# A change to a kernel

A Trainium2 kernel in raw Bass. Each change is traced through the code before it is run; then its result is given, and at the end why.

## The inputs

From the reference program:

~~~python
D_MODEL = 1024
BATCH = 1
SEQ = 256
DEPTH = 2
GRID_W = 64
CTX_LEN = 256
ATTN_HEADS = 4
ATTN_HEAD_DIM = 64
ATTN_V_DIM = 2 * ATTN_HEAD_DIM
ATTN_WIDTH = ATTN_HEADS * ATTN_V_DIM
CONV_WIDTH = D_MODEL // 4
CONV_K = 3
POOL_WIDTH = D_MODEL // 4
POOL_WINDOWS = (2, 4, 8, 16)
POOL_GROUPS = len(POOL_WINDOWS)
POOL_GROUP_DIM = POOL_WIDTH // POOL_GROUPS
MIX_WIDTH = ATTN_WIDTH + CONV_WIDTH + POOL_WIDTH
D_FF = 2816
ROPE_BASE = 10000.0
Q_BLOCK = 128
N_MOD = 9
EPS = 1e-6
COL_SIZES = (ATTN_WIDTH, ATTN_WIDTH, ATTN_WIDTH, CONV_WIDTH, CONV_WIDTH, CONV_WIDTH, POOL_WIDTH)
COL_SPLITS = tuple(int(v) for v in np.cumsum(COL_SIZES)[:-1])
IN_COLS = sum(COL_SIZES)
kernel_name = "hymba_diffattn_conv_pool_macaron_dit"
_drawn_inputs = setup_inputs
def setup_inputs(seed: int = 0) -> dict:
    key = jax.random.key(seed)
    ks = jax.random.split(key, 20)
    def n(k, shape, s):
        return jax.random.normal(k, shape, jnp.float32) * s
    return {
        "x": n(ks[0], (BATCH, SEQ, D_MODEL), 1.0),
        "c": n(ks[1], (BATCH, D_MODEL), 1.0),
        "ctx": n(ks[2], (BATCH, CTX_LEN, D_MODEL), 1.0),
        "c_ctx": n(ks[3], (D_MODEL,), 1.0),
        "norm_w": 1.0 + n(ks[4], (DEPTH, 3, D_MODEL), 0.1),
        "w_mod": n(ks[5], (DEPTH, D_MODEL, N_MOD * D_MODEL), 0.5 * D_MODEL ** -0.5),
        "b_mod": n(ks[6], (DEPTH, N_MOD * D_MODEL), 0.02),
        "ffn1_w_gu": n(ks[7], (DEPTH, D_MODEL, 2 * D_FF), D_MODEL ** -0.5),
        "ffn1_w_down": n(ks[8], (DEPTH, D_FF, D_MODEL), D_FF ** -0.5),
        "ffn2_w_gu": n(ks[9], (DEPTH, D_MODEL, 2 * D_FF), D_MODEL ** -0.5),
        "ffn2_w_down": n(ks[10], (DEPTH, D_FF, D_MODEL), D_FF ** -0.5),
        "w_in": n(ks[11], (DEPTH, D_MODEL, IN_COLS), D_MODEL ** -0.5),
        "w_out": n(ks[12], (DEPTH, MIX_WIDTH, D_MODEL), MIX_WIDTH ** -0.5),
        "q_norm_w": 1.0 + n(ks[13], (DEPTH, ATTN_HEAD_DIM), 0.1),
        "k_norm_w": 1.0 + n(ks[14], (DEPTH, ATTN_HEAD_DIM), 0.1),
        "lambda_qk": n(ks[15], (DEPTH, 4, ATTN_HEAD_DIM), 0.1),
        "subln_w": 1.0 + n(ks[16], (DEPTH, ATTN_V_DIM), 0.1),
        "conv_w": n(ks[17], (DEPTH, CONV_K, CONV_WIDTH), CONV_K ** -0.5),
        "pool_w": n(ks[18], (DEPTH, POOL_GROUPS, POOL_GROUP_DIM, POOL_GROUP_DIM), POOL_GROUP_DIM ** -0.5),
        "pool_scale": 1.0 + n(ks[19], (DEPTH, POOL_WIDTH), 0.1),
    }
def setup_inputs(seed=0):
    import zlib
    import numpy as np
    out = dict(_drawn_inputs(seed))
    spreads = {}
    factors = {'q_norm_w': 5.227, 'k_norm_w': 5.438, 'lambda_qk': 8.0, 'pool_scale': 3.214}
    for name, (base, spread) in spreads.items():
        noise = np.random.default_rng([zlib.crc32(name.encode()), seed]).standard_normal(out[name].shape)
        drawn = base * np.exp(spread * noise) if base else spread * noise
        out[name] = __import__('jax').numpy.asarray(drawn.astype(out[name].dtype))
    for name, factor in factors.items():
        out[name] = (out[name] * factor).astype(out[name].dtype)
    return out
~~~

## The kernel

This version passes the check below. Parts that the changes do not touch are left out, as marked.

~~~python
import math
from contextlib import ExitStack
import numpy as np
import concourse.bass as bass
from concourse import mybir
from concourse.alu_op_type import AluOpType as ALU
F32, F32R = mybir.dt.float32, mybir.dt.float32r
ACT = mybir.ActivationFunctionType
AX = mybir.AxisListType
P = 128
D = 1024
DC = D // P
S = 256
T = 2 * S
# ... lines 15 to 17 left out
H = 4
DH = 64
N_MOD = 9
# ... lines 21 to 46 left out
UC = HN // P * 2
# ... lines 48 to 51 left out
EARLY_MODS = 2
# ... lines 53 to 68 left out
for _name, _n in (("c", DC * 2), ("norm_w", DEPTH * 3 * DC * 2), ("b_mod", DEPTH * N_MOD * DC * 2),
                  ("eps", 1), ("sel", 2), ("ones", P),
                  ("qw", DEPTH), ("kw", DEPTH), ("subln", DEPTH), ("conv", DEPTH * 2 * 3),
                  ("pscale", DEPTH * 2),
                  ("cos", S), ("sin", S), ("rcnt", 2 * S), ("halves", P),
# ... lines 74 to 78 left out
NLAM = DEPTH * 4 * DH
def program(nc, wstream, wmod, cols, x_t, out):
    with ExitStack() as ctx:
        def sb(name, shape, dt=F32):
            return ctx.enter_context(nc.sbuf_tensor(name, shape, dt))
        def sem(name):
            return ctx.enter_context(nc.semaphore(name))
# ... lines 86 to 88 left out
        wlo = sb("wlo", [P, RING, TILES, P], F32R)
        whi = sb("whi", [P, SPL, TILES, P], F32R)
        h = sb("h", [P, DC, T])
        xh = sb("xh", [P, DC, T], F32R)
        xl = sb("xl", [P, DC, T], F32R)
        xh32 = xh[:, :, :].bitcast(F32)
        wm = sb("wm", [P, 2, 2, HN])
        K = sb("K", [P, NCOL])
        cs = sb("cs", [P, DC * 2])
        modc = sb("modc", [P, DEPTH * N_MOD, DC, 2])
        acol = sb("acol", [P, DEPTH * 3, DC, 2])
        gcol = sb("gcol", [P, DEPTH * 3, DC, 2])
        lamc = sb("lamc", [P, DEPTH, 8])
        qws = sb("qws", [P, 16])
        mrows = sb("mrows", [P, P])
        shared_a = sb("shared_a", [P, 3 * T])
# ... lines 105 to 107 left out
        shared_b = sb("shared_b", [P, 4 * T])
# ... lines 109 to 123 left out
        wm0_place = ExitStack()
        wm0 = wm0_place.enter_context(nc.sbuf_tensor("wm0", [P, DC, 2, 2 * HN], F32))
        wm0_rows = wm0_place.enter_context(nc.sbuf_tensor("wm0_rows", [P, 2, EARLY_MODS * P], F32))
        lamk = wm0_place.enter_context(nc.sbuf_tensor("lamk", [P, NLAM], F32))
        lamt = wm0_place.enter_context(nc.sbuf_tensor("lamt", [P, 2, DH], F32))
        wm0_place.close()
        kq = sb("kq", [P, 8, T])
        vt = sb("vt", [P, 4, T])
        cx = sb("cx", [P, 8, T])
        sqk = sb("sqk", [P, 2, T])
        lnk = sb("lnk", [P, T])
        rq = sb("rq", [P, 2, T])
        shf = sb("shf", [P, S])
        rot = sb("rot", [P, S])
        prob = sb("prob", [P, 2, 2, T])
        att = sb("att", [P, 3, T])
        difT = sb("difT", [P, 2, 4, P])
        of = sb("of", [P, 4, H, P])
        pad0 = sb("pad0", [P, 2, PW])
        pad1 = sb("pad1", [P, 2, PW])
        cu = sb("cu", [P, 2, 2, S + 2])
        cy = sb("cy", [P, 2, S])
        nmax = sb("nmax", [P, 2, 2, 2])
        lsum = sb("lsum", [P, 2, 2, 2])
# ... lines 148 to 153 stand in the diff
            assert i + n <= COLS[name][1]
            return K[:, a:a + n]
        cols_in = sem("cols_in")
        x_in = [sem(f"x_in{i}") for i in range(X_PARTS)]
        raw_in = [sem(f"raw_in{i}") for i in range(RING)]
        hi_done = sem("hi_done")
        lo_done = sem("lo_done")
        block_done = sem("block_done")
        wm_in = [sem(f"wm_in{i}") for i in range(2)]
        cs_done = sem("cs_done")
        cols2_in = sem("cols2_in")
        wm0_in = [sem(f"wm0_in{d}") for d in range(DC)]
        rows_zero = sem("rows_zero")
        rows_done = sem("rows_done")
        rows_out = sem("rows_out")
        start_turned = sem("start_turned")
        start_col = sem("start_col")
        wm_used = sem("wm_used")
        mod_acc = sem("mod_acc")
        mod_sum = sem("mod_sum")
        mod_rows = sem("mod_rows")
        mod_turned = sem("mod_turned")
        mod_col = sem("mod_col")
        part_done = sem("part_done")
        h_done = sem("h_done")
        sq_done = sem("sq_done")
        ssq_done = sem("ssq_done")
        stat_done = sem("stat_done")
        ln_done = sem("ln_done")
        rstd_done = sem("rstd_done")
        xt_done = sem("xt_done")
        xh_done = sem("xh_done")
        xl_done = sem("xl_done")
        silu_done = sem("silu_done")
        mul_done = sem("mul_done")
        ah_done = sem("ah_done")
        al_done = sem("al_done")
        evac = sem("evac")
        sqk_done = sem("sqk_done")
# ... lines 193 to 199 stand in the diff
        exp_done = sem("exp_done")
        dif_done = sem("dif_done")
        tr_done = sem("tr_done")
        difT_done = sem("difT_done")
        pv_done = sem("pv_done")
        of_done = sem("of_done")
        osq_done = sem("osq_done")
        ostat = sem("ostat")
        orstd = sem("orstd")
        oln = sem("oln")
        y_done = sem("y_done")
        ch_done = sem("ch_done")
        cl_done = sem("cl_done")
        os_done = sem("os_done")
        yh_done = sem("yh_done")
        yl_done = sem("yl_done")
        pads_zero = sem("pads_zero")
        x_free = sem("x_free")
        pooled_done = sem("pooled_done")
        pool_mm = sem("pool_mm")
        dve_step = sem("dve_step")
        lam_in = sem("lam_in")
        lam_red = sem("lam_red")
# ... lines 223 to 257 left out
        def units(l):
            whole = [(t, (hd,)) for t in range(2) for hd in range(H)]
            return whole + [(t, (hd, hd + 1)) for t in (2, 3) for hd in (0, 2)] if l == 0 else whole
        U0 = [0, 12]
        NU = [12, 8]
        ENDS = [(3, 7, 9, 11), (3, 7)]
        EV = [0, 20]
        def ntile(l):
            return T if l == 0 else S
        NT = [4, 2]
        TB = [0, 4]
        def stat_bank(b):
            return 6 + b % 2 if b < 6 else b - 6
# ... lines 271 to 302 left out
            sp.dma_start(lamk[:, :], cols[:, NCOL:NCOL + NLAM]).then_inc(lam_in, 16)
            load(4)
            for n in range(RING, NB):
                sp.wait_ge(block_done, n - RING + 1)
                load(n)
            for d in range(DC):
                sp.wait_ge(h_done, h_count(5, d, 0))
                sp.dma_start(out[d * P:(d + 1) * P, :], h[:, d, 0:S]).then_inc(out_sem, 16)
            sp.wait_ge(out_sem, 16 * DC)
        @block.gpsimd
        def _(pool):
            u0 = START_UNITS * PAIRS
            pool.wait_ge(wm0_in[DC - 1], 16)
            for c in range(2):
                pool.dma_start(wm[:, c, :, :].rearrange("p a n -> p (a n)"), wmod[u0 + c]).then_inc(wm_in[c], 16)
            def loads(a, b):
                with pool.Fori(a, b) as i:
                    for c in range(2):
                        pool.wait_ge(wm_used, i * 2 + (c - 1 - u0))
                        pool.dma_start(wm[:, c, :, :].rearrange("p a n -> p (a n)"),
                                       wmod[bass.ds(i * 2 + c, 1)].rearrange("a p n -> p (a n)"))\
                            .then_inc(wm_in[c], 16)
            def zeros(l):
                pool.wait_ge(evac, EV[l] + 1)
# ... lines 327 to 335 stand in the diff
                    pool.wait_ge(ch_done, 4 * l + k + 1)
                    pool.tensor_tensor(xl[:, c, 0:w], cx[:, c, 0:w], xh32[:, c, 0:w], ALU.subtract)\
# ... lines 338 to 348 stand in the diff
                act.wait_ge(raw_in[n % RING], 16 * (n // RING + 1))
                if n >= SPL:
                    act.wait_ge(block_done, n - SPL + 1)
                act.activation(whi[:, n % SPL, :, :].rearrange("p a b -> p (a b)"), raw[:, n % RING, :], ACT.Copy)\
                    .then_inc(hi_done, 1)
            def split_next(n):
                if n + SPL < NB:
                    split(n + SPL)
            def silu(f, j, n0, w):
                act.wait_ge(block_done, n0 + 2 * j + 2)
                if FC * f + j >= 2:
                    act.wait_ge(mul_done, FC * f + j - 1)
                act.activation(sil[:, j % 2, 0:w], ps[:, gu_bank(f, 2 * j), 0:w], ACT.Silu).then_inc(silu_done, 1)
            def hidden_high(f, j, w):
                act.wait_ge(mul_done, FC * f + j + 1)
                high = ah[:, j * T:j * T + w] if f < 3 else ah_last[:, j * w:(j + 1) * w]
                act.activation(high, af[:, j % 2, 0:w], ACT.Copy).then_inc(ah_done, 1)
            def ffn(l, st):
                f = 2 * l + (st == 2)
                n0 = PER_LAYER * l + (0 if st == 0 else FFN + MIX)
                m = 3 * l + st
                w = width(m)
                for j in range(FC):
                    split_next(n0 + 2 * j)
# ... lines 373 to 382 left out
                if f == 0:
                    act.wait_ge(lam_red, 1)
                    act.activation(lamc[:, :, 2:4], lamc[:, :, 0:2], ACT.Exp).then_inc(lam_exp, 1)
# ... lines 386 to 389 left out
            def high_last(d):
                act.wait_ge(h_done, h_count(4, d, 0))
                act.activation(xh_last[:, d, 0:S], h[:, d, 0:S], ACT.Identity, scale=acol[:, 5, d, 0:1]).then_inc(ha_hi, 1)
            def ffn_last():
# ... lines 394 to 396 left out
                for j in range(FC):
# ... lines 398 to 404 left out
                    act.activation(srow[:, j % 2, :, 0:1], ps[:, b:b + 2, S:S + 1], ACT.Copy).then_inc(srow_done, 1)
# ... lines 406 to 409 left out
                    act.activation(sil[:, j % 2, 0:w], gu_last[:, 0, :], ACT.Silu, bias=srow[:, j % 2, 0, 0:1])\
# ... lines 411 to 428 left out
            def root(m, s):
                a, g = slice(s * S, (s + 1) * S), 2 * m + s + 1
                act.wait_ge(stat_done, stat_count(m, s))
                act.activation(lnv[:, a], ps[:, STAT_BANK[m], a], ACT.Ln, bias=col("eps"), scale=1.0 / D)\
                    .then_inc(ln_done, 1)
                act.wait_ge(ln_done, g)
                act.activation(rstd[:, a], lnv[:, a], ACT.Exp, scale=-0.5).then_inc(rstd_done, 1)
            def high(m, s, d):
                l, st = divmod(m, 3)
                g = xstep(m, d, s)
                act.wait_ge(xt_done, g)
                act.activation(xh[:, d, s * S:(s + 1) * S], xt[:, (g - 1) % 4, :], ACT.Identity,
                               bias=modc[:, N_MOD * l + 3 * st, d, s:s + 1]).then_inc(xh_done, 1)
            def boundary(m, n):
                for d in range(JOINT, DC):
                    square(m, d, 0)
                split(n)
                root(m, 0)
                for d in range(DC):
                    high(m, 0, d)
                    if d == 2:
                        split(n + 1)
                    if d == 5:
                        split(n + 2)
                for d in range(JOINT, DC):
                    square(m, d, 1)
                split(n + 3)
                root(m, 1)
                for d in range(DC):
                    high(m, 1, d)
            def mixer(l):
# ... lines 460 to 466 stand in the diff
                        act.wait_ge(rq_done, qk)
                    act.activation(lnk[:, 0:wid(c)], ps[:, stat_bank(c), 0:wid(c)], ACT.Ln, bias=col("eps"),
# ... lines 469 to 481 stand in the diff
                        .then_inc(sqk_done, 1)
                    if b >= 1:
                        lnexp(b - 1)
                us = units(l)
                def unit_exp(k):
# ... lines 487 to 500 stand in the diff
                    u = U0[l] + k
                    act.wait_ge(tr_done, u + 1)
                    if u >= 2:
                        act.wait_ge(pv_done, u - 1)
                    act.activation(difT[:, u % 2, :, :], ps[:, 5, :].rearrange("p (a b) -> p a b", b=P), ACT.Copy)\
                        .then_inc(difT_done, 1)
                def conv_out(j):
                    act.wait_ge(block_done, n0 + CQ + j + 1)
                    act.activation(cx[:, C_SLOTS[j], 0:w], ps[:, 6 + j % 2, 0:w], ACT.Copy).then_inc(evac, 1)
                def tile_square(t):
                    g = TB[l] + t
                    act.wait_ge(of_done, g + 1)
                    if t >= 2:
                        act.wait_ge(ostat, g - 1)
                    act.activation(sqk[:, g % 2, :], of[:, t, :, :].rearrange("p h q -> p (h q)"), ACT.Square)\
                        .then_inc(osq_done, 1)
                def tile_rstd(t, p):
                    g = TB[l] + t
                    act.wait_ge(ostat, g + 1)
                    if t >= 1:
                        act.wait_ge(orstd, g)
                    else:
                        act.wait_ge(rq_done, 8 * (l + 1))
                    act.activation(lnk[:, :], ps[:, idle_bank(p), :], ACT.Ln, bias=col("eps"), scale=1.0 / P)\
                        .then_inc(oln, 1)
                    act.wait_ge(oln, g + 1)
# ... lines 527 to 533 stand in the diff
                    act.wait_ge(y_done, 4 * l + k + 1)
                    act.activation(xh[:, c, 0:w], cx[:, c, 0:w], ACT.Copy).then_inc(ch_done, 1)
                def tile_high(t):
                    act.wait_ge(os_done, TB[l] + t + 1)
                    act.activation(xh[:, 0:H, t * P:(t + 1) * P], of[:, t, :, :], ACT.Copy).then_inc(yh_done, 1)
                split_next(n0 + VQ)
                lnexp(QKB - 1)
                split_next(n0 + VQ + 1)
                unit_exp(0)
                split_next(n0 + VQ + 2)
                unit_exp(1)
                act.wait_ge(block_done, n0 + CQ)
                for t in sorted(range(4), key=value_copied):
                    act.activation(vt[:, t, :], ps[:, 4 + t, :], ACT.Copy).then_inc(evac, 1)
                split_next(n0 + VQ + 3)
                unit_exp(2)
                for p in range(1, STEPS):
                    if p % 2 == 0:
                        conv_out(p // 2 - 1)
                    if p - 1 < len(us):
                        unit_copy(p - 1)
                    for t, e in enumerate(ENDS[l]):
                        if p == e + 3:
                            tile_square(t)
# ... lines 558 to 572 left out
                for t in range(2, NT[l]):
# ... lines 574 to 580 left out
                else:
                    act.wait_ge(mod_col, UNITS)
                    act.activation(xh_last[:, :, S:XW], modc[:, N_MOD + 6, :, :], ACT.Copy).then_inc(shift_hi, 1)
# ... lines 584 to 588 left out
                    act.activation(lnv[:, 0:S], ps[:, STAT_BANK[m], 0:S], ACT.Ln, bias=col("eps"), scale=1.0 / D)\
                        .then_inc(ln_done, 1)
                    act.wait_ge(ln_done, 2 * m + 1)
                    act.activation(rstd_last, lnv[:, 0:S], ACT.Exp, scale=-0.5).then_inc(rstd_done, 1)
            act.wait_ge(cols_in, 16)
            act.activation(cs[:, :], col("c", 0, DC * 2), ACT.Silu).then_inc(cs_done, 1)
# ... lines 595 to 597 left out
            def start_rows(d):
# ... lines 599 to 601 left out
                act.activation(wm0_rows[:, d % 2, :], ps[:, ROWS_BANKS[d % 2], 0:EARLY_MODS * P], ACT.Copy)\
# ... lines 603 to 608 left out
            act.activation(lnv[:, :], ps[:, STAT_BANK[0], :], ACT.Ln, bias=col("eps"), scale=1.0 / D)\
                .then_inc(ln_done, 2)
            act.wait_ge(ln_done, 2)
            act.activation(rstd[:, :], lnv[:, :], ACT.Exp, scale=-0.5).then_inc(rstd_done, 2)
# ... lines 613 to 629 left out
            for l in range(DEPTH):
                ffn(l, 0)
                mixer(l)
# ... lines 633 to 636 left out
        def _(dve):
# ... lines 638 to 650 left out
            def mod_pair(u, p):
# ... lines 652 to 655 left out
                for r in range(2):
                    c = 2 * p + r
                    for v in range(2):
                        sc = cs[:, 2 * c + v:2 * c + v + 1]
                        src, acc = wm[:, p % 2, r, :], macc[:, v, :]
                        if c == 0:
                            ins = dve.tensor_scalar(acc, src, sc, None, ALU.mult)
                        else:
                            dve.wait_ge(mod_acc, base + 2 * c + v - 1)
                            ins = dve.scalar_tensor_tensor(acc, src, sc, acc, ALU.mult, ALU.add)
                        ins.then_inc(mod_acc, 1)
                dve.wait_ge(mod_acc, base + 4 * p + 4)
                dve.sem_inc(wm_used, 1)
# ... lines 669 to 671 left out
            def mod_columns(f):
# ... lines 673 to 675 left out
                bias = col("b_mod", u0 * UC, n * UC).rearrange("p (u j v) -> p u j v", u=n, v=2)
                flat = modc[:, :, :, :].rearrange("p a b c -> p (a b c)")[:, u0 * UC:(u0 + n) * UC]
                dve.tensor_tensor(flat.rearrange("p (u j v) -> p u j v", u=n, v=2), turned, bias, ALU.add)\
                    .then_inc(mod_col, n)
            def hidden(f, j, w):
                dve.wait_ge(silu_done, FC * f + j + 1)
                dve.tensor_tensor(af[:, j % 2, 0:w], sil[:, j % 2, 0:w], ps[:, gu_bank(f, 2 * j + 1), 0:w], ALU.mult)\
# ... lines 683 to 688 left out
            def gate_columns(m):
                l, st = divmod(m, 3)
                dve.wait_ge(mod_col, 2 * (N_MOD * l + 3 * st + 3))
                own(dve.tensor_scalar(gcol[:, m, :, :], modc[:, N_MOD * l + 3 * st + 2, :, :],
                                      1.0 if st == 1 else 0.5, None, ALU.mult))
            def update(m, d, bank, s=None):
                for v in range(streams(m + 1)) if s is None else (s,):
                    ins = dve.scalar_tensor_tensor(h[:, d, v * S:(v + 1) * S], ps[:, bank, v * S:(v + 1) * S],
                                                   gcol[:, m, d, v:v + 1], h[:, d, v * S:(v + 1) * S],
                                                   ALU.mult, ALU.add)
# ... lines 699 to 710 left out
            def scale_columns(m):
                l, st = divmod(m, 3)
                dve.wait_ge(mod_col, 2 * (N_MOD * l + 3 * st + 2))
                own(dve.scalar_tensor_tensor(
                    acol[:, m, :, :].rearrange("p a b -> p (a b)"),
                    modc[:, N_MOD * l + 3 * st + 1, :, :].rearrange("p a b -> p (a b)"), 1.0,
                    col("norm_w", m * DC * 2, DC * 2), ALU.add, ALU.mult))
            def scaled(m, s, d):
# ... lines 719 to 723 left out
                dve.scalar_tensor_tensor(xt[:, (g - 1) % 4, :], h[:, d, s * S:(s + 1) * S],
                                         acol[:, m, d, s:s + 1], rstd[:, s * S:(s + 1) * S],
                                         ALU.mult, ALU.mult).then_inc(xt_done, 1)
# ... lines 727 to 826 left out
            def low_last(d):
                dve.wait_ge(ha_hi, d + 1)
                dve.scalar_tensor_tensor(xl_last[:, d, 0:S], h[:, d, 0:S], acol[:, 5, d, 0:1],
                                         xh_last[:, d, 0:S].bitcast(F32), ALU.mult, ALU.subtract).then_inc(ha_lo, 1)
            def ffn_last():
# ... lines 832 to 836 left out
                for j in range(FC):
# ... lines 838 to 844 left out
                    dve.tensor_tensor(gu_last, ps[:, b:b + 2, 0:S], rows, ALU.mult).then_inc(gu_scaled, 1)
# ... lines 846 to 848 left out
                    dve.scalar_tensor_tensor(af[:, j % 2, 0:w], gu_last[:, 1, :], srow[:, j % 2, 1, 0:1],
                                             sil[:, j % 2, 0:w], ALU.add, ALU.mult).then_inc(mul_done, 1)
# ... lines 851 to 866 left out
            def conv_sum(l, c):
# ... lines 868 to 871 left out
                dve.wait_ge(evac, EV[l] + CQ + 5 + c)
                dve.wait_ge(pads_zero, 2 * l + 1)
                own(dve.tensor_tensor(u[:, :, 1:S + 1], sv(c), sv(2 + c), ALU.mult))
                own(dve.tensor_scalar(y, u[:, :, 1:S + 1], K[:, cw + 1:cw + 2], None, ALU.mult))
                own(dve.scalar_tensor_tensor(y, u[:, :, 0:S], K[:, cw:cw + 1], y, ALU.mult, ALU.add))
                own(dve.scalar_tensor_tensor(y, u[:, :, 2:S + 2], K[:, cw + 2:cw + 3], y, ALU.mult, ALU.add))
            def conv_gate(l, c):
                w = ntile(l)
                dve.wait_ge(evac, EV[l] + CQ + 7 + c)
                dve.tensor_tensor(cx[:, 4 + c, 0:w], cx[:, c, 0:w], cx[:, 4 + c, 0:w], ALU.mult).then_inc(y_done, 1)
            def pool_begin(l, c):
                ns = ntile(l) // S
                dve.wait_ge(evac, EV[l] + CQ + 1 + c)
# ... lines 885 to 887 left out
            def pool_window(l, c, k):
                ns = ntile(l) // S
                src, dst = (pad0, pad1) if k % 2 == 0 else (pad1, pad0)
                win = WINDOWS[k]
                a, b = (1, 0) if k == 0 else (win // 4, -(win // 4))
                lo, hi = win // 2, PW - win // 2 + 1
                own(dve.tensor_tensor(dst[:, 0:ns, lo:hi], src[:, 0:ns, lo - a:hi - a],
                                      src[:, 0:ns, lo - b:hi - b], ALU.add))
                if k >= 2 * c:
                    g = k - 2 * c
                    pr = slice(64 * g, 64 * g + 64)
                    own(dve.tensor_tensor(cy[pr, 0:ns, :], dst[pr, 0:ns, PADW:PADW + S], rc(c, ns)[pr], ALU.mult))
            def pool_end(l, c):
                ns = ntile(l) // S
                u = cx[:, 6 + c, 0:ns * S].rearrange("p (s t) -> p s t", t=S)
                dve.tensor_tensor(u, cy[:, 0:ns, :], u, ALU.subtract).then_inc(pooled_done, 1)
            def pool_scale(l, c, p):
                w = ntile(l)
                dve.wait_ge(pool_mm, 2 * l + c + 1)
                dve.tensor_scalar(cx[:, 6 + c, 0:w], ps[:, idle_bank(p), 0:w], col("pscale", 2 * l + c), None, ALU.mult)\
                    .then_inc(y_done, 1)
            def rc(c, ns):
                a = COLS["rcnt"][0] + c * S
                return K[:, a:a + S].rearrange("p (o t) -> p o t", o=1).broadcast_to([P, ns, S])
# ... lines 912 to 921 stand in the diff
                dve.tensor_tensor(kq[:, b, 0:S], kq[:, b, 0:S], rot[:, :], ALU.add).then_inc(qk_ready, 1)
            def lambda_sums():
                for l in range(DEPTH):
                    for b in range(2):
                        a = l * 4 * DH + 2 * b * DH
                        own(dve.tensor_tensor(lamt[:, b, :], lamk[:, a:a + DH], lamk[:, a + DH:a + 2 * DH], ALU.mult))
                        own(dve.tensor_reduce(lamc[:, l, b:b + 1], lamt[:, b, :], AX.X, ALU.add))
# ... lines 929 to 934 stand in the diff
                    own(dve.tensor_scalar(lamc[:, l, 5:6], lamc[:, l, 4:5], lam_init[l], None, ALU.subtract))
                    own(dve.tensor_scalar(lamc[:, l, 6:7], col("subln", l), 1.0 - lam_init[l], None, ALU.mult))
            def mixer(l):
                n0, w = B_win[l], ntile(l)
                for b in range(QKB + 1):
                    split_next(n0 + b)
                    if b >= 1:
                        rope(l, b - 1)
                us = units(l)
                def unit_max(k):
                    t, hds = us[k]
                    u = U0[l] + k
                    dve.wait_ge(score_done, u + 1)
                    if u >= 2:
                        dve.wait_ge(exp_done, u - 1)
                    b0 = 2 * (u % 2)
                    n = len(hds)
                    dve.tensor_reduce(nmax[:, u % 2, :, 0:n], ps[:, b0:b0 + 2, :].rearrange("p b (j k) -> p b j k", j=n),
                                      AX.X, ALU.max, negate=True).then_inc(max_done, 1)
                def unit_dif(k):
                    t, hds = us[k]
                    u = U0[l] + k
                    n = len(hds)
                    wk = T // n
                    dve.wait_ge(exp_done, u + 1)
                    own(dve.reciprocal(linv[:, u % 2, :, 0:n], lsum[:, u % 2, :, 0:n]))
                    dve.tensor_scalar(nlin[:, u % 2, 0:n], linv[:, u % 2, 1, 0:n], lamc[:, l, 5:6], None, ALU.mult)
                    if u >= 3:
                        dve.wait_ge(tr_done, u - 2)
                    for j in range(n):
                        keys = slice(j * wk, (j + 1) * wk)
                        ins = dve.tensor_scalar(att[:, u % 3, keys], prob[:, u % 2, 0, keys],
                                                linv[:, u % 2, 0, j:j + 1], None, ALU.mult)
                    own(ins)
                    for j in range(n):
                        keys = slice(j * wk, (j + 1) * wk)
                        ins = dve.scalar_tensor_tensor(att[:, u % 3, keys], prob[:, u % 2, 1, keys],
                                                       nlin[:, u % 2, j:j + 1], att[:, u % 3, keys],
                                                       ALU.mult, ALU.add)
                    ins.then_inc(dif_done, 1)
                    dve.wait_ge(dif_done, u + 1)
                def tile_out(t):
                    g = TB[l] + t
                    dve.wait_ge(pv_done, U0[l] + ENDS[l][t] + 1)
                    dve.tensor_copy(of[:, t, :, :], ps[:, 4, :].rearrange("p (h q) -> p h q", h=H))\
                        .then_inc(of_done, 1)
                def tile_scale(t):
# ... lines 982 to 984 left out
                    dve.scalar_tensor_tensor(flat(of[:, t, :, :]), flat(of[:, t, :, :]), lamc[:, l, 6:7],
                                             rq[:, g % 2, :], ALU.mult, ALU.mult).then_inc(os_done, 1)
                def tile_low(t):
                    dve.wait_ge(yh_done, TB[l] + t + 1)
                    q = slice(t * P, (t + 1) * P)
                    dve.tensor_tensor(xl[:, 0:H, q], of[:, t, :, :], xh32[:, 0:H, q], ALU.subtract)\
# ... lines 991 to 1034 left out
                for t in range(NT[l]):
# ... lines 1036 to 1067 left out
            def start_columns(d):
                dve.wait_ge(start_turned, d + 1)
                turned = ps[:, TURN_BANKS[d % 2], 0:2 * EARLY_MODS].rearrange("p (a v) -> p a v", v=2)
                bias = col("b_mod", 0, EARLY_MODS * DC * 2).rearrange("p (a c v) -> p a c v", a=EARLY_MODS, v=2)
                dve.tensor_tensor(modc[:, 0:EARLY_MODS, d, :], turned, bias[:, :, d, :], ALU.add)\
                    .then_inc(start_col, 1)
                dve.wait_ge(start_col, d + 1)
                own(dve.scalar_tensor_tensor(acol[:, 0, d, :], modc[:, 1, d, :], 1.0, col("norm_w", 2 * d, 2),
                                             ALU.add, ALU.mult))
# ... lines 1077 to 1091 left out
            dve.sem_inc(mod_col, START_UNITS)
            split(3)
            for l in range(DEPTH):
                ffn(l, 0)
                mixer(l)
# ... lines 1097 to 1100 left out
        def _(pe):
# ... lines 1102 to 1194 left out
            def start_turn(d):
# ... lines 1196 to 1198 left out
                for a in range(EARLY_MODS):
                    ins = pe.matmul(ps[:, TURN_BANKS[d % 2], 2 * a:2 * a + 2], wm0_rows[:, d % 2, a * P:(a + 1) * P],
                                    col("sel", 0, 2), start=True, stop=True)
# ... lines 1202 to 1211 left out
            def opening():
                def ones(n, w=T):
                    for _ in range(n):
                        pe.matmul(ps[:, SPARE_BANK, 0:w], col("ones", 0, P), K[:, 0:w], start=True, stop=True)
# ... lines 1216 to 1256 left out
                pe.sem_inc(mod_sum, START_UNITS)
            def mod_sums(f, u):
                pe.wait_ge(mod_acc, unit_steps(u + 1))
                for v in range(2):
                    r = 2 * (u - UNIT_AT[f][0]) + v
                    for j in range(HN // P):
                        ins = pe.matmul(ps[32 * j:32 * j + 32, ROWS_BANK, 0:P], col("pick", 31 - r, 32),
# ... lines 1264 to 1266 left out
            def mod_turn(f):
                pe.wait_ge(mod_rows, f + 1)
                pe.transpose(ps[:, TURN_BANK, 0:P], mrows[:, :], col("ident", 0, P)).then_inc(mod_turned, 1)
            def norm_stat(m, s=None):
# ... lines 1271 to 1273 left out
                pe.matmul(ps[:, STAT_BANK[m], a:b], col("ones", 0, P), ssq[:, a:b], start=True, stop=False)
                pe.wait_ge(sq_done, sq_count(m, DC - 1, q))
                pe.matmul(ps[:, STAT_BANK[m], a:b], col("ones", 0, P), sq[:, (DC - 1) % 2, a:b], start=False, stop=True)\
# ... lines 1277 to 1317 left out
                        mod_sums(f, LATE_UNIT)
                    if nu and b == ROWS_AT[f] + 1:
                        mod_turn(f)
                if nu:
                    pe.wait_ge(mod_col, SET_ENDS[f])
                    pe.wait_ge(mod_rows, f + 1)
                main = HALF - TAIL
                for b in range(main):
                    down(1, b, by_row, DN_BANKS[1], final=main - 1).then_inc(block_done, 1)
                pe.wait_ge(h_done, H0[m] + JOINT)
                for b in range(main, HALF - 1):
                    down(1, b, by_row, DN_BANKS[0], 0, S, first=main)
                down(1, HALF - 1, by_bank, DN_BANKS[0], 0, S, first=main, parts=4)
                pe.wait_ge(h_done, H0[m] + 2 * JOINT)
                for b in range(main, HALF - 1):
                    down(1, b, by_row, DN_BANKS[1], S, T, first=main).then_inc(block_done, 1)
                    if b == main:
                        norm_stat(m + 1, 0)
                down(1, HALF - 1, by_bank, DN_BANKS[1], S, T, first=main, parts=3).then_inc(block_done, 1)
            def mixer(l):
                n0, w = B_win[l], ntile(l)
                m = 3 * l + 1
                def stat(b):
                    qk, wb = 8 * l + b, T if b < 4 else w
# ... lines 1342 to 1349 stand in the diff
                    if b >= 4:
                        pe.wait_ge(evac, EV[l] + b - 3)
                        pe.wait_ge(sqk_done, 8 * l + b - 3)
                    column_block(n0 + b, b % 4, 0, T if b < 4 else w)
                    if b == FIRST:
                        stat(1)
                    stat(b - 1)
                def value_block(b):
                    n = n0 + VQ + b
                    pe.wait_ge(lo_done, n + 1)
                    for r in range(2):
                        c = 2 * b + r
                        wh = whi[:, n % SPL, 4 * r:4 * r + 4, :].rearrange("p a b -> p (a b)")
                        wl = wlo[:, n % RING, 4 * r:4 * r + 4, :].rearrange("p a b -> p (a b)")
                        for t in range(4):
                            ins = three(ps[:, 4 + t, :], xh[:, c, t * P:(t + 1) * P], xl[:, c, t * P:(t + 1) * P],
                                        wh, wl, c == 0, c == DC - 1)
                    ins.then_inc(block_done, 1)
                us = units(l)
                def scores(k):
                    t, hds = us[k]
                    u = U0[l] + k
                    n = len(hds)
                    wk = T // n
                    if k >= 2:
                        pe.wait_ge(exp_done, u - 1)
                    for j, hd in enumerate(hds):
                        for b in range(2):
                            rows = slice(DH * b, DH * b + DH)
                            ins = pe.matmul(ps[:, 2 * (u % 2) + b, j * wk:(j + 1) * wk],
                                            kq[rows, H + hd, t * P:(t + 1) * P], kq[rows, hd, T - wk:T],
                                            start=True, stop=True)
                    ins.then_inc(score_done, 1)
                def turn(k):
                    u = U0[l] + k
                    pe.wait_ge(dif_done, u + 1)
                    if k == 0:
                        pe.wait_ge(evac, EV[l] + VQ + 1 + value_copied(1))
                    else:
                        pe.wait_ge(difT_done, u)
                    for j in range(4):
                        ins = pe.transpose(ps[:, 5, j * P:(j + 1) * P], att[:, u % 3, j * P:(j + 1) * P],
                                           col("ident", 0, P))
                    ins.then_inc(tr_done, 1)
                def values(k):
                    t, hds = us[k]
                    u = U0[l] + k
                    n = len(hds)
                    nk = 4 // n
                    pe.wait_ge(difT_done, u + 1)
                    if k == 0:
                        pe.wait_ge(evac, EV[l] + CQ)
                    if hds[0] == 0 and t >= 1:
                        pe.wait_ge(of_done, TB[l] + t)
                    for a, hd in enumerate(hds):
# ... lines 1405 to 1408 left out
                def tile_stat(t, p):
                    g = TB[l] + t
                    pe.wait_ge(osq_done, g + 1)
                    pe.wait_ge(evac, EV[l] + CQ + p // 2)
                    pe.matmul(ps[:, idle_bank(p), :], col("ones", 0, P), sqk[:, g % 2, :], start=True, stop=True)\
                        .then_inc(ostat, 1)
                def pool_mix(c, p):
                    pe.wait_ge(pooled_done, 2 * l + c + 1)
                    pe.wait_ge(evac, EV[l] + CQ + p // 2)
                    pe.matmul(ps[:, idle_bank(p), 0:w], col("poolw", (2 * l + c) * P, P), cx[:, 6 + c, 0:w],
                              start=True, stop=True).then_inc(pool_mm, 1)
                def half_block(p):
                    j, half = divmod(p, 2)
                    n = n0 + CQ + j
                    if half == 0:
                        pe.wait_ge(lo_done, n + 1)
                        pe.wait_ge(evac, EV[l] + (VQ + 1 + value_copied(2 + j) if j < 2 else CQ + j - 1))
                        if j in (3, 5):
                            pe.wait_ge(y_done, 4 * l + (j - 1) // 2)
                        for t, e in enumerate(ENDS[l]):
                            if e + 5 == p:
                                pe.wait_ge(oln, TB[l] + t + 1)
                    order = TAIL_CHUNKS if j == CB - 1 else range(DC)
                    for q in range(4 * half, 4 * half + 4):
                        ins = three(ps[:, 6 + j % 2, 0:w], whi[:, n % SPL, order[q], :], wlo[:, n % RING, order[q], :],
                                    xh[:, order[q], 0:w], xl[:, order[q], 0:w], q == 0, q == DC - 1)
                    if half == 1:
                        ins.then_inc(block_done, 1)
                    elif j == CB - 1:
                        ins.then_inc(x_free, 1)
                def out_part(d, chunks, a, b, start=False, stop=False, last=False):
                    n = n0 + OQ + d
                    pe.wait_ge(lo_done, n + 1)
                    for q, c in enumerate(chunks):
                        ins = three(ps[:, d, a:b], whi[:, n % SPL, c, :], wlo[:, n % RING, c, :], xh[:, c, a:b],
                                    xl[:, c, a:b], start and q == 0, stop and q == len(chunks) - 1)
                    if last:
                        ins.then_inc(block_done, 1)
                pe.wait_ge(rq_done, 8 * l + 6)
                value_block(0)
# ... lines 1449 to 1454 stand in the diff
                value_block(3)
                for p in range(STEPS):
                    if p + 2 < len(us):
                        scores(p + 2)
                    if 0 <= p - 1 < len(us):
                        turn(p - 1)
                    if 0 <= p - 2 < len(us):
                        values(p - 2)
                    for t, e in enumerate(ENDS[l]):
                        if p == e + 4:
                            tile_stat(t, p)
                    if p in (5, 9):
                        pool_mix((p - 5) // 4, p)
                    half_block(p)
                pe.wait_ge(exp_done, U0[l] + len(us))
                for k in range(3):
                    pe.wait_ge(cl_done, 4 * l + k + 1)
                    for d in range(FIRST):
                        out_part(d, TAIL_CHUNKS[k:k + 1], 0, w, start=k == 0)
                if l == 0:
                    pe.wait_ge(yl_done, TB[l] + 2)
                    for d in range(FIRST):
                        out_part(d, range(4), 0, S)
# ... lines 1478 to 1480 left out
                pe.wait_ge(yl_done, TB[l] + NT[l])
# ... lines 1482 to 1498 left out
            for l in range(DEPTH):
                ffn(l, 0)
                mixer(l)
# ... lines 1502 to 1509 left out
def kernel(x, c, ctx, c_ctx, norm_w, w_mod, b_mod, ffn1_w_gu, ffn1_w_down, ffn2_w_gu, ffn2_w_down,
# ... lines 1511 to 1539 left out
    nf = DH // 4
# ... lines 1541 to 1543 left out
    cos = np.repeat(np.cos(ang)[:, :, None], 2, 2).reshape(S, DH).T
    sin = np.stack([-np.sin(ang), np.sin(ang)], 2).reshape(S, DH).T
    win = np.repeat(np.array(WINDOWS), DH)[:, None]
    cnt = np.minimum(t + win // 2, S) - np.maximum(t - win // 2, 0)
    pw = np.zeros((DEPTH, 2, P, P), np.float32)
# ... lines 1549 to 1551 left out
    pieces = {
# ... lines 1553 to 1556 left out
        "kw": np.tile(f(k_norm_w).T, (2, 1)),
# ... lines 1558 to 1560 left out
        "eps": np.full((P, 1), EPS),
# ... lines 1562 to 1567 left out
        "halves": np.kron(np.eye(2), np.ones((DH, DH))),
# ... lines 1569 to 1571 left out
    cols = np.zeros((P, NCOL + NLAM), np.float32)
# ... lines 1573 to 1583 left out
~~~

## The check

Each version is built for the chip and then run in the instruction-level simulator with its race detector on. The run must end, and the outputs must be finite and agree with the reference within bounds. A version can fail by a data race, a semaphore race, a deadlock, NaN or inf, wrong values, a read of memory that it has not written, or a refusal by the build. The simulator fills memory that was never written with NaN and refuses most reads of bytes that still belong to an earlier tile.

## Change 1, to the kernel above

~~~diff
--- before.py
+++ after.py
@@ -148,6 +148,9 @@
         linv = sb("linv", [P, 2, 2, 2])
         nlin = sb("nlin", [P, 2, 2])
         srow = sb("srow", [P, 2, 2, 8])
+        qrstd = sb("qrstd", [P, H, 4, 2])
+        qln = sb("qln", [P, 4, 2])
+        ebias = sb("ebias", [P, 2, 2, 2])
         ps = ctx.enter_context(nc.psum_tensor("ps", [P, 8, T], F32))
         def col(name, i=0, n=1):
             a = COLS[name][0] + i
@@ -193,7 +196,9 @@
         qk_stat = sem("qk_stat")
         lnk_done = sem("lnk_done")
         rq_done = sem("rq_done")
-        qk_used = sem("qk_used")
+        k_used = sem("k_used")
+        qws_done = sem("qws_done")
+        bias_done = sem("bias_done")
         qk_ready = sem("qk_ready")
         score_done = sem("score_done")
         max_done = sem("max_done")
@@ -327,9 +332,27 @@
                 pool.memset(cu[:, :, :, :], 0.0)
                 pool.memset(pad0[:, :, :], 0.0)
                 pool.memset(pad1[:, :, :], 0.0).then_inc(pads_zero, 1)
+            def zeros_between(l):
                 pool.wait_ge(pooled_done, 2 * l + 1)
                 pool.memset(pad0[:, :, :], 0.0)
                 pool.memset(pad1[:, :, :], 0.0).then_inc(pads_zero, 1)
+            def exp_bias(l, k):
+                t, hds = units(l)[k]
+                u, n = U0[l] + k, len(hds)
+                pool.wait_ge(rq_done, 8 * l + H + hds[-1] + 1)
+                pool.wait_ge(max_done, u + 1)
+                if u >= 2:
+                    pool.wait_ge(exp_done, u - 1)
+                pool.tensor_tensor(ebias[:, u % 2, :, 0:n], nmax[:, u % 2, :, 0:n],
+                                   qrstd[:, hds[0]:hds[0] + n, t, :].rearrange("p h b -> p b h"), ALU.mult)\
+                    .then_inc(bias_done, 1)
+            def mixer(l):
+                zeros(l)
+                for k in range(NU[l]):
+                    if k == 6:
+                        zeros_between(l)
+                    exp_bias(l, k)
+                conv_pool_low(l)
             def conv_pool_low(l):
                 w = ntile(l)
                 for k, c in enumerate(TAIL_CHUNKS[:4]):
@@ -338,11 +361,9 @@
                         .then_inc(cl_done, 1)
             after_mix = (LATE_UNIT + 1) * PAIRS // 2 + 1
             loads(u0 // 2 + 1, after_mix)
-            zeros(0)
-            conv_pool_low(0)
+            mixer(0)
             loads(after_mix, UNITS * PAIRS // 2)
-            zeros(1)
-            conv_pool_low(1)
+            mixer(1)
         @block.scalar
         def _(act):
             def split(n):
@@ -460,7 +481,18 @@
                 n0, w = B_win[l], ntile(l)
                 def wid(b):
                     return T if b < 4 else w
+                def q_lnexp(c):
+                    qk, nt = 8 * l + c, NT[l]
+                    act.wait_ge(qk_stat, qk + 1)
+                    act.wait_ge(rq_done, qk)
+                    act.activation(qln[:, 0:nt, :].rearrange("p t b -> p (t b)"), ps[:, stat_bank(c), 0:2 * nt], ACT.Ln,
+                                   bias=col("eps"), scale=1.0 / DH).then_inc(lnk_done, 1)
+                    act.wait_ge(lnk_done, qk + 1)
+                    act.activation(qrstd[:, c - 4, 0:nt, :], qln[:, 0:nt, :], ACT.Exp, scale=-0.5).then_inc(rq_done, 1)
                 def lnexp(c):
+                    if c >= 4:
+                        q_lnexp(c)
+                        return
                     qk = 8 * l + c
                     act.wait_ge(qk_stat, qk + 1)
                     if qk >= 1:
@@ -469,13 +501,18 @@
                                    scale=1.0 / DH).then_inc(lnk_done, 1)
                     act.wait_ge(lnk_done, qk + 1)
                     if c >= 2:
-                        act.wait_ge(qk_used, qk - 1)
+                        act.wait_ge(k_used, 4 * l + c - 1)
                     act.activation(rq[:, c % 2, 0:wid(c)], lnk[:, 0:wid(c)], ACT.Exp, scale=-0.5)\
                         .then_inc(rq_done, 1)
                 for b in range(QKB):
                     split_next(n0 + b)
                     act.wait_ge(block_done, n0 + b + 1)
-                    act.activation(kq[:, b, 0:wid(b)], ps[:, b % 4, 0:wid(b)], ACT.Copy).then_inc(evac, 1)
+                    if b < 4:
+                        act.activation(kq[:, b, 0:wid(b)], ps[:, b % 4, 0:wid(b)], ACT.Copy).then_inc(evac, 1)
+                    else:
+                        act.wait_ge(qws_done, 1)
+                        act.activation(kq[:, b, 0:wid(b)], ps[:, b % 4, 0:wid(b)], ACT.Identity,
+                                       scale=qws[:, l:l + 1]).then_inc(evac, 1)
                     if b >= 2:
                         act.wait_ge(qk_stat, 8 * l + b - 1)
                     act.activation(sqk[:, b % 2, 0:wid(b)], ps[:, b % 4, 0:wid(b)], ACT.Square)\
@@ -487,14 +524,17 @@
                     t, hds = us[k]
                     u = U0[l] + k
                     wk = T // len(hds)
-                    act.wait_ge(max_done, u + 1)
+                    if k == 0:
+                        act.wait_ge(rq_done, 8 * (l + 1))
+                    act.wait_ge(bias_done, u + 1)
                     if u >= 2:
                         act.wait_ge(dif_done, u - 1)
                     for b in range(2):
                         for j in range(len(hds)):
                             keys = slice(j * wk, (j + 1) * wk)
                             ins = act.activation(prob[:, u % 2, b, keys], ps[:, 2 * (u % 2) + b, keys], ACT.Exp,
-                                                 bias=nmax[:, u % 2, b, j:j + 1],
+                                                 bias=ebias[:, u % 2, b, j:j + 1],
+                                                 scale=qrstd[:, hds[j], t, b:b + 1],
                                                  accum_out=lsum[:, u % 2, b, j:j + 1])
                     ins.then_inc(exp_done, 1)
                 def unit_copy(k):
@@ -527,7 +567,7 @@
                     if t >= 2:
                         act.wait_ge(os_done, g - 1)
                     else:
-                        act.wait_ge(qk_used, 8 * (l + 1))
+                        act.wait_ge(k_used, 4 * (l + 1))
                     act.activation(rq[:, g % 2, :], lnk[:, :], ACT.Exp, scale=-0.5).then_inc(orstd, 1)
                 def chunk_high(k):
                     c = TAIL_CHUNKS[k]
@@ -912,10 +952,13 @@
             def rope(l, b):
                 qk = 8 * l + b
                 wb = T if b < 4 else ntile(l)
-                dve.wait_ge(rq_done, qk + 1)
-                dve.scalar_tensor_tensor(kq[:, b, 0:wb], kq[:, b, 0:wb], col("kw", l) if b < 4 else qws[:, l:l + 1],
-                                         rq[:, b % 2, 0:wb], ALU.mult, ALU.mult).then_inc(qk_used, 1)
-                dve.wait_ge(qk_used, qk + 1)
+                if b < 4:
+                    dve.wait_ge(rq_done, qk + 1)
+                    dve.scalar_tensor_tensor(kq[:, b, 0:wb], kq[:, b, 0:wb], col("kw", l), rq[:, b % 2, 0:wb],
+                                             ALU.mult, ALU.mult).then_inc(k_used, 1)
+                    dve.wait_ge(k_used, 4 * l + b + 1)
+                else:
+                    dve.wait_ge(evac, EV[l] + b + 1)
                 own(dve.stream_shuffle(shf[:, :], kq[:, b, 0:S], [(p + 16) % 32 for p in range(32)]))
                 dve.tensor_tensor(kq[:, b, 0:S], kq[:, b, 0:S], col("cos", 0, S), ALU.mult)
                 own(dve.tensor_tensor(rot[:, :], shf[:, :], col("sin", 0, S), ALU.mult))
@@ -929,6 +972,7 @@
                 dve.sem_inc(lam_red, 1)
             def lambda_ends():
                 own(dve.tensor_scalar(qws[:, 0:DEPTH], col("qw", 0, DEPTH), DH ** -0.5, None, ALU.mult))
+                dve.sem_inc(qws_done, 1)
                 dve.wait_ge(lam_exp, 1)
                 for l in range(DEPTH):
                     own(dve.tensor_tensor(lamc[:, l, 4:5], lamc[:, l, 3:4], lamc[:, l, 2:3], ALU.subtract))
@@ -1342,8 +1386,14 @@
                     pe.wait_ge(sqk_done, qk + 1)
                     if b >= 2:
                         pe.wait_ge(rq_done, qk - 1)
-                    pe.matmul(ps[:, stat_bank(b), 0:wb], col("halves", 0, P), sqk[:, b % 2, 0:wb], start=True, stop=True)\
-                        .then_inc(qk_stat, 1)
+                    if b < 4:
+                        pe.matmul(ps[:, stat_bank(b), 0:wb], col("halves", 0, P), sqk[:, b % 2, 0:wb],
+                                  start=True, stop=True).then_inc(qk_stat, 1)
+                        return
+                    for t in range(NT[l]):
+                        ins = pe.matmul(ps[:, stat_bank(b), 2 * t:2 * t + 2], sqk[:, b % 2, t * P:(t + 1) * P],
+                                        col("halves", DH - 1, 2), start=True, stop=True)
+                    ins.then_inc(qk_stat, 1)
                 first_blocks(m, n0)
                 stat(0)
                 for b in range(FIRST, QKB):
@@ -1449,6 +1499,7 @@
                 stat(QKB - 1)
                 value_block(1)
                 pe.wait_ge(qk_ready, 8 * (l + 1))
+                pe.wait_ge(lnk_done, 8 * (l + 1))
                 scores(0)
                 value_block(2)
                 scores(1)
~~~

### Trace

1. The diff, hunk by hunk.
   - SBUF adds `qrstd` [P,4,4,2], `qln` [P,4,2], `ebias` [P,2,2,2]: 128 + 32 + 32 bytes per partition.
   - `qk_used` becomes `k_used`; `qws_done` and `bias_done` are new.
   - Pool: the second half of `zeros` moves to `zeros_between`, run before unit 6. `exp_bias` is new, and `mixer(l)` orders them.
   - ACT: `q_lnexp` for c = 4..7; the `rq` guard uses `k_used`; q copies become Identity with `scale=qws`.
   - ACT `unit_exp`: waits on `bias_done`, uses `ebias` and a `qrstd` scale. `tile_rstd`: guard on `k_used`.
   - DVE `rope`: the q multiply is removed and replaced by a wait on `evac`. `lambda_ends` increments `qws_done`.
   - PE `stat`: for b >= 4, NT[l] matmuls with `sqk` stationary and two columns of `halves`. A `lnk_done` wait precedes `scores(0)`.

2. Space: growth is 192 bytes and the total cannot be formed from the printed lines. Skipped.

3. The statistic. `halves` is `np.kron(np.eye(2), np.ones((DH, DH)))`, so column 63 is one on rows 0..63 and column 64 on rows 64..127. `col("halves", DH - 1, 2)` takes exactly those. The matmul `sqk[:, b%2, t*P:(t+1)*P].T @ that` puts query t*128+p on partition p, with columns 2t, 2t+1 holding the sums of the two halves. For l=0 columns 0..7 are written and `0:2 * nt` reads 8; for l=1 it is 4 and 4. Each has `start=True`: the Trainium skill's PSUM page says this clears bits over the bank and not data, and nothing accumulates here, so earlier columns survive. The increment is on the last matmul; the tensor engine page states that matmuls complete in program order. Operands are SBUF in, PSUM out. The result is sound.

4. The algebra. The old q was raw·qws·rstd, then rotated. `rstd` is one number per query and half, and rotation mixes dimensions only inside a 64-row half, so it factors out of each score. Scores have the query on partitions (`kq[rows, H + hd, t * P:...]` is stationary), and the bias is `nmax*qrstd` = -rstd·max. With `qrstd` positive the exponent is rstd·(s - max). Head index: c-4 = hd; half index b matches `DH * b`. The square still reads raw PSUM, before the weight. Values agree.

5. `qws` on ACT. Who writes it before the first read? `own(dve.tensor_scalar(qws[:, 0:DEPTH], ...))`, then `sem_inc(qws_done, 1)`; ACT waits `qws_done >= 1`. The body of `own` is not printed, but `lam_red` uses the same form after owned operations. Could the wait hang? The call of `lambda_ends` is not printed. The DVE mixer's first loop is printed whole, and the old `rope(l, 4)` read `qws` there, so a call comes before that loop. Its later wait for `lam_exp` is met in ACT's first ffn, and the new increment precedes that wait. No cycle.

6. Counts of the rstd chain. `q_lnexp(4)`, l=0: waits `qk_stat >= 5`, `rq_done >= 4`; raises `lnk_done` to 5, waits 5, raises `rq_done` to 5. c=7, l=1: waits 16 and 15, ends at 16 and 16. The `rq_done >= qk` wait also covers reuse of `qln`. `lnexp(2)` rewrites `rq[:,0]` and waits `k_used >= 4l+1`, the read by rope 0; `lnexp(3)` waits 4l+2 for rope 1. `tile_rstd` waits `4*(l+1)`, after ropes 2 and 3, the last readers. All agree.

7. `rope` for q. `evac` rises once per block in order, so `EV[l]+b+1` is the copy of block b: 5 for b=4, l=0; 28 for b=7, l=1. The removed multiply had a wait on itself; did that protect `rot` against the preceding add's read? The owned shuffle stands in the same place, between the add of b-1 and the next write of `rot`, so a completed operation still separates them. `shf` had its reader owned. Closed. Columns S..T of q on layer 0 are written by ACT only and reach PE through `evac`, rope 7 and `qk_ready`.

8. PSUM banks 0..3 at `scores(0)` and `scores(1)`. `stat_bank(6)` = 0 and `stat_bank(7)` = 1. The old order came through rope 7's wait on `rq_done`, now gone. Can scores overwrite statistics before Ln reads them? `pe.wait_ge(lnk_done, 8 * (l + 1))` is met only after the last Ln. Bank 3's square is covered also: Ln 7 waited for `qk_stat`, whose matmul waited for `sqk_done`. Banks 6 and 7 before `value_block(0)` are guarded by `rq_done >= 8l+6`, through c=5. No collision.

9. `exp_bias`, unit by unit. u=0 waits `rq_done >= 8*0+4+0+1 = 5`, `max_done >= 1`, writes slot 0. u=2 waits also `exp_done >= 1`, so exp 0 has read slot 0. u=8 has hds (0,1), t=2, n=2: waits `rq_done >= 6`; the operands are [P,2,2] after `p h b -> p b h`. u=12 (layer 1): `rq_done >= 13`, `exp_done >= 11`. `nmax` reuse: `unit_max(u)` waits `exp_done >= u-1`; exp u-2 followed `bias_done`, so Pool has read it. All operands are SBUF, legal for GpSimd. ACT reads PSUM scores after `bias_done`, which follows `max_done` and `score_done`.

10. `unit_exp` reads `qrstd` as its scale on ACT, which wrote it; the ScalarE table page allows per-partition pointers. `if k == 0: act.wait_ge(rq_done, 8 * (l + 1))` covers the same-engine read. Rewriting for layer 1 follows all of layer 0's exps and Pool reads, since ACT waited `bias_done >= 12` and later tile steps wait on `os_done`, downstream of exp.

11. Pool's new queue order: can it deadlock? Pool serves units 0..5, then waits `pooled_done >= 2l+1`, then unit 6. Two cycles are conceivable: DVE waiting for exp 6 before `pool_end(l, 0)`, or DVE waiting for the second `pads_zero` before `unit_max(5)`. The DVE step loop that decides is left out. What is printed: PE runs `pool_mix(0)` at p=5, after `scores(7)` and `turn(4)`; the second pool mix is at p=9; `conv_out(0)` and `conv_out(1)`, which feed the two pools, stand at ACT p=2 and p=4. So the first pooling is consumed about when unit 5 or 6 is in turn, and the second starts no earlier than the fourth step, where maxima near unit 6 are due. The boundary at 6 fits both sides, but it is not proved.

12. Pool's earlier `loads(..., after_mix)` and later `conv_pool_low` keep their places around the mixer. PE needs `cl_done` only after all steps and after `exp_done` for every unit, so the units ahead of it do not form a cycle in printed lines. The `loads` waits on `wm_used` must be met before unit 0 now, not only before the pads; the DVE lines for the late unit are left out.

13. Weighing. No printed line shows a fault: counts, slots, banks and algebra close. The riskiest new access is `scores(0)` over statistic banks 0 and 1, closed by the `lnk_done` wait. The remaining exposure is a deadlock at `zeros_between`, resting on unprinted DVE order. The forecast is a pass.

Verdict before the run: it passes the check (chance of passing: 82 in 100).

### Result

The version passed the check. It also gave the right result on a Trainium2 chip.

## Why change 1 passed

A near version failed with a data race:

~~~text
PsumBankConflict: PSUM bank conflict (core 0): PE WRITE(ps) and the earlier Activation READ(ps) both use PSUM bank 1, partitions 0-31, and nothing orders them: the earlier instruction is Activation instruction #222 and engine PE is only synchronized with Activation instructions through #221.
Prior Instruction I-1459 : ACT Activation wait:S[rq_done]>=7 out=[dt.float32@qln_set:[[8, 128], [1, 8]]] in=[dt.float32@ps_set+512:[[4096, 128], [1, 8]], dt.float32@K_set+400:[[2409, 128], [1, 1]], 0.015625, 0] func=ActivationFunctionType.Ln  update:S[lnk_done]++1
[cut]
~~~

From that version to this one:

~~~diff
--- before.py
+++ after.py
@@ -1500,4 +1500,5 @@
                 value_block(1)
                 pe.wait_ge(qk_ready, 8 * (l + 1))
+                pe.wait_ge(lnk_done, 8 * (l + 1))
                 scores(0)
                 value_block(2)
~~~

The change could most easily have broken at `scores(0)`, which writes banks `2 * (u % 2) + b`, that is 0 and 1. `stat_bank(6)` is 0 and `stat_bank(7)` is 1, so the last two q statistics lie there until ACT's `Ln` has read them.

Before the change, `rope` for block 7 waited on `rq_done`, so `qk_ready` carried that order to PE. Now q blocks wait only on `evac`, which rises at the copy, before the square, the statistic and the `Ln`. `pe.wait_ge(lnk_done, 8 * (l + 1))` restores the order: it is met only when the eighth `Ln` of the layer has completed.

The near version lacks just that line. Its message names an ACT `Ln` with `wait:S[rq_done]>=7`, input `ps_set+512` and `S[lnk_done]++1`: `q_lnexp(7)` on layer 0, reading bank 1. The PE write is not named by id; it is likely the b=1 matmul of `scores(0)`.

The deciding rule is in the message, "nothing orders them". The Trainium skill's PSUM page agrees: PE writing and ScalarE reading one bank and quadrant at once is a hardware error. The changed version ran right on a chip; the near version on a chip is not run.

The trace in hindsight. Step 8 decided it: it named banks 0 and 1, saw that the order through `rope` 7 was "now gone", and closed it with the `lnk_done` wait that the near version lacks. The recounts hold: 192 bytes, `rq_done` 5, 6 and 13 for units 0, 8 and 12, and `evac` 28 for block 7 of layer 1.

Step 11 rested on the left-out DVE step loop, and its placing of unit 6 was a guess; the pass settles that no deadlock arises there. Step 12 left the `wm_used` waits to unprinted lines, which the pass also settles. Step 5 relied on the unprinted `own` and on an inferred call of `lambda_ends`.

To carry over. When a change drops a wait that also carried order to a third engine, list each PSUM bank that engine next overwrites, find, for its last reader, a semaphore raised by that read or by a later compute instruction of the reader's engine, and see that the overwriting engine waits for it.
